# A change to a kernel

A Trainium2 kernel in raw Bass for eight cores. Each change is traced through the code before it is run; then its result is given, and at the end why.

## The inputs

From the reference program:

~~~python
D_MODEL = 1024
BATCH = 8
SEQ = 2048
DEPTH = 1
ATTN_HEADS = 8
HEAD_DIM = 64
ATTN_WIDTH = ATTN_HEADS * HEAD_DIM
MOBA_BLOCK = 256
MOBA_TOPK = 3
ROPE_THETA = 500000.0
ROPE_DIM = HEAD_DIM // 4
QUERY_CHUNK = 16
POOL_WINDOWS = (2, 4, 8, 16)
POOL_GROUPS = len(POOL_WINDOWS)
POOL_GROUP_WIDTH = 128
POOL_WIDTH = POOL_GROUPS * POOL_GROUP_WIDTH
D_FF = 4 * D_MODEL
IN_WIDTH = 3 * ATTN_WIDTH + POOL_WIDTH + 2 * D_MODEL
RMS_EPS = 1e-6
kernel_name = "hybrid_moba_multiscale_pool_gated_block"
def setup_inputs(seed: int = 0) -> dict:
    key = jax.random.key(seed)
    ks = jax.random.split(key, 14)
    f32 = jnp.float32
    def nrm(k, shape, fan_in):
        return jax.random.normal(k, shape, f32) * (fan_in ** -0.5)
    x = jax.random.normal(ks[0], (BATCH, SEQ, D_MODEL), f32)
    norm_mix = 1.0 + 0.02 * jax.random.normal(ks[1], (DEPTH, D_MODEL), f32)
    w_in = nrm(ks[2], (DEPTH, D_MODEL, IN_WIDTH), D_MODEL)
    q_norm = 1.0 + 0.02 * jax.random.normal(ks[3], (DEPTH, HEAD_DIM), f32)
    k_norm = 1.0 + 0.02 * jax.random.normal(ks[4], (DEPTH, HEAD_DIM), f32)
    w_pool_grp = nrm(ks[5], (DEPTH, POOL_GROUPS, POOL_GROUP_WIDTH, POOL_GROUP_WIDTH), POOL_GROUP_WIDTH)
    pool_scale = 1.0 + 0.02 * jax.random.normal(ks[6], (DEPTH, POOL_WIDTH), f32)
    w_up_attn = nrm(ks[7], (DEPTH, ATTN_WIDTH, D_MODEL), ATTN_WIDTH)
    w_up_pool = nrm(ks[8], (DEPTH, POOL_WIDTH, D_MODEL), POOL_WIDTH)
    w_out = nrm(ks[9], (DEPTH, D_MODEL, D_MODEL), D_MODEL)
    norm_mlp = 1.0 + 0.02 * jax.random.normal(ks[10], (DEPTH, D_MODEL), f32)
    w_ff1 = nrm(ks[11], (DEPTH, D_MODEL, D_FF), D_MODEL)
    w_ff2 = nrm(ks[12], (DEPTH, D_FF, D_MODEL), D_FF)
    return {"x": x, "norm_mix": norm_mix, "w_in": w_in, "q_norm": q_norm, "k_norm": k_norm,
            "w_pool_grp": w_pool_grp, "pool_scale": pool_scale, "w_up_attn": w_up_attn,
            "w_up_pool": w_up_pool, "w_out": w_out, "norm_mlp": norm_mlp,
            "w_ff1": w_ff1, "w_ff2": w_ff2}
~~~

## The kernel

This version passes the check below. Parts that the changes do not touch are left out, as marked.

~~~python
import numpy as np
from contextlib import ExitStack
import concourse.bass as bass
import concourse.mybir as mybir
from concourse.bass_utils import run_bass_kernel_spmd
F32 = mybir.dt.float32
BF16 = mybir.dt.bfloat16
AF = mybir.ActivationFunctionType
ALU = mybir.AluOpType
AX = mybir.AxisListType
S = 2048
D = 1024
NT = 16
H = 8
DH = 64
NB = 8
NEG = -240000.0
EPS = 1e-6
N_CORES = 8
def build_nc():
    nc = bass.Bass("TRN2", target_bir_lowering=False)
    def din(name, shape):
        return nc.dram_tensor(name, list(shape), F32, kind="ExternalInput").ap()
# ... lines 24 to 29 left out
    w_out_d = din("w_out", [D, D])
    w_ff1_d = din("w_ff1", [D, 4096])
    w_ff2_d = din("w_ff2", [4096, D])
    c_small_d = din("c_small", [128, 24])
    gmlp_vec_d = din("gmlp_bc", [128, D])
    gmix_vec_d = din("gmix_vec", [1, D])
    c_gv_d = din("c_gv", [64])
    c_rope_d = din("c_rope", [128, NT * 32])
    c_band_d = din("c_band", [128, 12, 128])
    c_ind_d = din("c_ind", [4, 32, S])
    out_d = nc.dram_tensor("out", [S, D], F32, kind="ExternalOutput").ap()
    es = ExitStack()
    with es:
        RAWB = 103 * 2048 + 256
        raw = nc.alloc_sbuf_tensor("raw", [128, RAWB // 2], BF16)
        def view(off, shape, dt, p0=0):
            esz = 2 if dt == BF16 else 4
            n = 1
            for s_ in shape[1:]:
                n *= s_
            assert off % 4 == 0 and off + n * esz <= RAWB, (off, shape)
            v = raw[p0:p0 + shape[0], off // 2: off // 2 + n * esz // 2]
            if dt != BF16:
                v = v.bitcast(dt)
            if len(shape) == 3:
                v = v.rearrange("p (a b) -> p a b", a=shape[1])
            elif len(shape) == 4:
                v = v.rearrange("p (a b c) -> p a b c", a=shape[1], b=shape[2])
            return v
        KB = 1024
        A0 = 0
# ... lines 61 to 67 left out
        tri01 = view(A0 + 768, [128, 128], BF16)
        rope_t = view(A0 + 1024, [128, NT, 32], F32)
        rank_sb = view(A0 + 1024, [128, H, 8, 8], F32)
        small_c = view(A0 + 3072, [128, 24], F32)
        psc_c = small_c[:, 16:20]
        gcolT_q = small_c[:, 20:21]
        gcolT_k = small_c[:, 21:22]
        gv_qk = view(A0 + 3200, [128, 64], F32)
        gv_q = gv_qk[:, 0:32]
        gv_k = gv_qk[:, 32:64]
        eps_c = view(A0 + 3456, [128, 1], F32)
        ones_b = view(A0 + 3664, [128, 2], BF16)
        band = view(A0 + 3680, [128, 12, 128], BF16)
# ... lines 81 to 106 left out
        NXS = 4
        xslot = [view(D0 + 16 * KB + i * 4 * KB, [128, D], F32) for i in range(NXS)]
        NPT = 5
        PT = [view(D0 + 16 * KB + i * KB, [128, 512], BF16) for i in range(NPT)]
# ... lines 111 to 113 left out
        gmlp_bc = view(G0 + 1536, [128, D], F32)
# ... lines 115 to 125 left out
        rope_q = view(E0 + 20 * KB, [128, NT, 32], F32)
        rope_k = view(E0 + 22 * KB, [128, NT, 32], F32)
        NU = 8
# ... lines 129 to 143 left out
        banks = [es.enter_context(nc.psum_tensor("bank%d" % i, [128, 512], F32)) for i in range(8)]
        def bank_f(i):
            return banks[i][:, :]
        def bank_bf(i):
            return banks[i][:, :].bitcast(BF16)
        CG_Q, CG_K, CG_V, CG_U = 0, 1, 2, 3
        QVU = (CG_Q, CG_V, CG_U)
        SEM = {}
        def sem(name):
            SEM[name] = es.enter_context(nc.semaphore(name))
            return SEM[name]
# ... lines 155 to 164 left out
        s_gain, s_wgs, s_kmean, s_qevD, s_bevD = (sem("s_gain"), sem("s_wgs"), sem("s_kmean"), sem("s_qevD"),
                                                  sem("s_bevD"))
# ... lines 167 to 173 left out
        s_id = sem("s_id")
        s_vone, s_qz, s_rope, s_tri, s_maskP = sem("s_vone"), sem("s_qz"), sem("s_rope"), sem("s_tri"), sem("s_maskP")
        d_x = [sem("d_x%d" % i) for i in range(NXS)]
        d_gmix, d_small, d_gv, d_rope = sem("d_gmix"), sem("d_small"), sem("d_gv"), sem("d_rope")
        d_w = {cg: [sem("d_w%d_%d" % (cg, j)) for j in range(2)] for cg in (CG_Q, CG_V, CG_U)}
        d_wkf = [sem("d_wkf%d" % i) for i in range(4)]
        d_band, d_wg, d_wup, d_gmlp = sem("d_band"), sem("d_wg"), sem("d_wup"), sem("d_gmlp")
# ... lines 181 to 192 left out
            def __init__(self, engine):
                self.engine = engine
                self.passed = {}
            def wait_ge(self, s_, n):
                if n > self.passed.get(s_.name, 0):
                    self.engine.wait_ge(s_, n)
                    self.passed[s_.name] = n
        V_LAG, Q_LAG, U_LAG, NT_PE = 3, 7, 12, 9
        def normed_in(r):
            return [r + 3] if r + 3 < NT else []
        def transposed_in(r):
            return {4: [5, 6], 5: [7], 6: [8]}.get(r, [r + 1] if r < 4 else [])
        NR = NT + Q_LAG
        LAST_U = NR - 1 - U_LAG
        def has(n):
            return 0 <= n < NT
        def ktr_in(r):
            if r <= 8:
                return {3: [0], 4: [1], 5: [2, 3], 6: [4], 7: [5], 8: [6, 7]}.get(r, [])
            return [r - 1] if has(r - 1) else []
        jobs, norms, tps = [], [], []
        tps.append(("x", 0))
        for r in range(NR):
            if has(r):
                jobs.append((CG_K, r))
                norms.append((CG_K, r))
            for tt in transposed_in(r):
                tps.append(("x", tt))
            if has(r - V_LAG):
                jobs.append((CG_V, r - V_LAG))
            for tt in ktr_in(r):
                tps.append(("k", tt))
            if has(r - Q_LAG):
                jobs.append((CG_Q, r - Q_LAG))
                norms.append((CG_Q, r - Q_LAG))
# ... lines 228 to 233 left out
        LAST_B = LAST_U - 1
        NJ_MAIN = len(jobs)
        for tt in range(LAST_U + 1, NT):
# ... lines 237 to 240 left out
        TAIL = {0: [("U", 11)], 1: [("b", 10)], 2: [("U", 12)], 3: [("q", 15)], 4: [("U", 13)], 5: [("b", 11)],
                6: [("U", 14)], 7: [("b", 12)], 8: [("U", 15)], 9: [("b", 13)], 11: [("b", 14)], 13: [("b", 15)]}
        late_bank3 = [it_ for si_ in sorted(TAIL) for it_ in TAIL[si_] if it_[0] != "U"]
        def pj_bank(ji):
            return 4 + ji % 4 if ji < NJ_MAIN else 6 + (ji - NJ_MAIN) % 2
        def wait_pj_read(eng, ji):
            cg, tt = jobs[ji]
            if cg == CG_V:
                eng.wait_ge(s_vev, tt + 1)
            elif cg == CG_U:
                eng.wait_ge(s_uev, tt + 1)
            else:
                eng.wait_ge(s_sc, 3 * norm_of[jobs[ji]] + 3)
        def wait_q_ev(eng, tt):
            if tt < 8:
                eng.wait_ge(s_qevA, 2 * tt + 2)
            else:
                eng.wait_ge(s_qevD, 2 * (tt - 8) + 2)
        def wait_b_ev(eng, tt):
            if tt <= LAST_B:
                eng.wait_ge(s_bevA, tt + 1)
            else:
                eng.wait_ge(s_bevD, tt - LAST_B)
        def wait_tp_read(eng, what, tt):
            if what == "x":
                eng.wait_ge(s_xev, tt + 1)
            elif what == "k":
                eng.wait_ge(s_kev, tt + 1)
            elif what == "q":
                wait_q_ev(eng, tt)
            else:
                wait_b_ev(eng, tt)
        MISC = 3
# ... lines 274 to 283 left out
        NS = len(steps)
        LOOK = 4
# ... lines 286 to 293 left out
        def misc_free(x_):
            return all(abs(x_ - u_) > 2 for u_ in misc_used)
# ... lines 296 to 321 left out
        def wait_probs(eng, si):
            if si not in mask_on:
                eng.wait_ge(s_exp, si + 1)
            elif mask_on[si] == "pool":
                eng.wait_ge(s_maskP, mask_no[si])
            else:
                eng.wait_ge(s_maskD, mask_no[si])
        SL_D, SL_E, SL_C = 0, 1, 2
        N_ATT = 14
# ... lines 331 to 340 left out
        NU_ALL = len(units)
# ... lines 342 to 352 left out
        def slice_views(k):
            w_ = wsl[slot_of[k]]
            return (w_[:, 0:1024].rearrange("p (c n) -> p c n", c=8),
                    w_[:, 1024:2048].rearrange("p (c n) -> p c n", c=8),
                    w_[:, 2048:2560].rearrange("p (c n) -> p c n", c=4))
        G_START = 14
        n_chunks = 6 * N_ATT + 8
        G_STEP = (NS + 3.5 - G_START) / n_chunks
# ... lines 361 to 388 left out
        def ff2_pieces(fq, tg, i):
            if (fq, tg, i) == (3, 0, 3):
                return ((0, 512), (512, 768), (768, 1024))
            return ((0, 512), (512, 1024))
# ... lines 393 to 407 left out
        def wait_group(eng, n):
            eng.wait_ge(s_f1, ff_groups[:n].count("ff1"))
            eng.wait_ge(s_f2, ff_groups[:n].count("ff2"))
        def program_pe():
            e = nc.tensor
            pe = Stream(e)
            def x_transpose(tt):
                n = tp_of[("x", tt)]
                if n >= 3:
                    wait_tp_read(pe, *tps[n - 3])
                pe.wait_ge(s_id, 2)
                pe.wait_ge(s_mul, tt + 1)
                tps_ = bank_bf(n % 3)
                for c in range(8):
                    ins = e.transpose(out=tps_[:, c * 128:(c + 1) * 128], in_=hb0[tt % 3][:, c * 128:(c + 1) * 128],
                                      identity=ident_b)
                ins.then_inc(s_xT, 1)
            def project(cg, tt):
                ji = ji_of[(cg, tt)]
                bk = pj_bank(ji)
                if ji >= NJ_MAIN + 2:
                    wait_pj_read(pe, ji - 2)
                elif ji >= NJ_MAIN:
                    wait_pj_read(pe, max(j_ for j_ in range(NJ_MAIN) if pj_bank(j_) == bk))
                elif ji >= 4:
                    wait_pj_read(pe, ji - 4)
                if tt < NT_PE:
                    pe.wait_ge(s_xev, tt + 1)
                else:
                    pe.wait_ge(d_trd[tt % 3], 16 * ((tt - NT_PE) // 3 + 1))
                for q in range(4):
                    if cg == CG_K:
                        pe.wait_ge((s_wkA, s_wkD)[q % 2], q // 2 + 1)
                    else:
                        pe.wait_ge(d_w[cg][q // 2], 16)
                    if ji == 0 and q == 2:
                        x_transpose(1)
                    for c in range(2 * q, 2 * q + 2):
                        ins = e.matmul(bank_f(bk), lhsT=hT[:, c, tt * 128:(tt + 1) * 128], rhs=wqkvu[cg][:, c, :],
                                       start=(c == 0), stop=(c == 7))
                ins.then_inc(s_pj, 1)
            def k_transpose(tt):
                n = tp_of[("k", tt)]
                if n >= 3:
                    wait_tp_read(pe, *tps[n - 3])
                sl = norm_of[(CG_K, tt)]
                pe.wait_ge(s_const, 2)
                pe.wait_ge(s_rope, 4 * sl + 4)
                tps_ = bank_bf(n % 3)[:, 0:512]
                for pr in range(4):
                    e.transpose(out=tps_[:, pr * 128:(pr + 1) * 128], in_=qtok[sl % 3][:, pr * 128:(pr + 1) * 128],
                                identity=ident_b)
                for pr in range(4):
                    ins = e.matmul(ksum_ps[:, pr, tt, :], lhsT=qtok[sl % 3][:, pr * 128:(pr + 1) * 128], rhs=ones_b,
                                   start=True, stop=True)
                ins.then_inc(s_ktr, 1)
            def q_transpose(tt, bk):
                sl = norm_of[(CG_Q, tt)]
                pe.wait_ge(s_rope, 4 * sl + 4)
                tps_ = bank_bf(bk)[:, 0:512]
                for pr in range(4):
                    ins = e.transpose(out=tps_[:, pr * 128:(pr + 1) * 128],
                                      in_=qtok[sl % 3][:, pr * 128:(pr + 1) * 128], identity=ident_b)
                ins.then_inc(s_qtr, 1)
            def band_mm(tt, bk):
                pe.wait_ge(d_band, 16)
                pe.wait_ge(s_uev, tt + 1)
                for g in range(4):
                    kind = 2 if tt == 0 else 0
                    ins = e.matmul(bank_f(bk)[:, g * 128:(g + 1) * 128], lhsT=u_sb[tt % NU][:, g * 128:(g + 1) * 128],
                                   rhs=band[:, g * 3 + kind, :], start=True, stop=True)
                    if tt > 0:
                        ins = e.matmul(bank_f(bk)[:, g * 128:g * 128 + 16],
                                       lhsT=u_sb[(tt - 1) % NU][:, g * 128:(g + 1) * 128],
                                       rhs=band[:, g * 3 + 1, 0:16], start=False, stop=True, skip_group_check=True)
                ins.then_inc(s_band, 1)
            pe.wait_ge(s_const, 3)
            pe.wait_ge(d_gmix, 16)
            for hf in range(2):
                e.matmul(bank_f(6 + hf), lhsT=ones_row, rhs=gmix_row[:, hf * 512:(hf + 1) * 512], start=True,
                         stop=True).then_inc(s_gmm0, 1)
            x_transpose(0)
            for r in range(NR):
                if has(r):
                    project(CG_K, r)
                if r > 0:
                    for tt in transposed_in(r):
                        x_transpose(tt)
                if has(r - V_LAG):
                    project(CG_V, r - V_LAG)
                for tt in ktr_in(r):
                    k_transpose(tt)
                if has(r - Q_LAG):
                    project(CG_Q, r - Q_LAG)
                if has(r - Q_LAG - 1):
                    n = tp_of[("q", r - Q_LAG - 1)]
                    wait_tp_read(pe, *tps[n - 3])
                    q_transpose(r - Q_LAG - 1, n % 3)
                if has(r - U_LAG):
                    project(CG_U, r - U_LAG)
                if has(r - U_LAG - 1):
                    n = tp_of[("b", r - U_LAG - 1)]
                    wait_tp_read(pe, *tps[n - 3])
                    band_mm(r - U_LAG - 1, n % 3)
            def late_item(what, tt):
# ... lines 513 to 567 left out
            def wait_misc(kind, k):
                n = misc_seq.index((kind, k))
                if n == 0:
                    wait_tp_read(pe, *late_bank3[-1])
                elif misc_seq[n - 1][0] == "sel":
                    pe.wait_ge(s_gcp, misc_seq[n - 1][1] + 1)
                else:
                    pe.wait_ge(s_bcp, 2 * misc_seq[n - 1][1] + 2)
            def gate_scores(k):
                tt = 8 + k
                wait_misc("sel", k)
                pe.wait_ge(s_kmean, 2)
                wait_q_ev(pe, tt)
                for h in range(H):
                    ins = e.matmul(gate_ps[:, h, :], lhsT=qTz[:, h, tt * 128:(tt + 1) * 128], rhs=kmeanT[:, h // 2, :],
                                   start=True, stop=True)
                ins.then_inc(s_gmm, 1)
            def bias_transpose(k):
                wait_misc("tr", k)
                pe.wait_ge(s_b8, 2 * k + 2)
                e.transpose(out=bank_bf(MISC)[:, 0:128], in_=bias8[k % 2], identity=ident_b).then_inc(s_gtr, 1)
            def gate_mm(m, which, bk, cs, done):
                fc, tg = units[m]
                k = use_of[units[m]]
                w_ = slice_views(k)[which]
                pe.wait_ge(d_sl[slot_of[k]], 16 * load_no[k])
                for c in cs:
                    ins = e.matmul(bank_f(bk), lhsT=w_[:, c, :], rhs=hT[:, c, tg * 512:(tg + 1) * 512],
                                   start=(c == 0), stop=(c == 7))
                if cs[-1] == 7:
                    ins.then_inc(done, 1)
            def up_attn_mm(m, bk):
                fc, tg = units[m]
                w_ = slice_views(use_of[units[m]])[2]
                pe.wait_ge(d_oT[0], 32 * (tg + 1))
                pe.wait_ge(d_oT[1], 32 * (tg + 1))
                for c in range(4):
                    ins = e.matmul(bank_f(bk), lhsT=w_[:, c, :], rhs=o_attnT[:, c, tg * 512:(tg + 1) * 512],
                                   start=(c == 0), stop=(c == 3))
                ins.then_inc(s_ua, 1)
            def up_pool_mm(m, bk):
                fc, tg = units[m]
                pe.wait_ge(s_wpe0, 4)
                pe.wait_ge(s_wpe1, 4)
                wait_b_ev(pe, 4 * tg + 3)
                for g in range(4):
                    ins = e.matmul(bank_f(bk), lhsT=Wp[:, g, fc * 128:(fc + 1) * 128],
                                   rhs=pooledT[:, g, tg * 512:(tg + 1) * 512], start=(g == 0), stop=(g == 3))
                ins.then_inc(s_up, 1)
# ... lines 617 to 730 left out
        def program_act():
            e = nc.scalar
            act = Stream(e)
            def x_square(tt):
                act.wait_ge(d_x[tt % NXS], 16 * (tt // NXS + 1))
                act.wait_ge(s_xsq, tt)
                e.activation(out=junk, in_=xslot[tt % NXS], func=AF.Square,
                             accum_out=ss1[:, tt:tt + 1]).then_inc(s_xsq, 1)
                act.wait_ge(s_xsq, tt + 1)
                e.activation(out=rstd1[:, tt:tt + 1], in_=ss1[:, tt:tt + 1], func=AF.Sqrt, scale=1.0 / D,
                             bias=eps_c[:, 0:1]).then_inc(s_xrt, 1)
            def qk_square(cg, tt):
                n = norm_of[(cg, tt)]
                ji = ji_of[(cg, tt)]
                act.wait_ge(s_red, n - 1)
                act.wait_ge(s_pj, ji + 1)
                e.activation(out=sq_sb[n % 2], in_=bank_f(pj_bank(ji)), func=AF.Square).then_inc(s_sq, 1)
            def qk_root(cg, tt):
                n = norm_of[(cg, tt)]
                if n >= 4:
                    act.wait_ge(s_sc, 3 * (n - 4) + 3)
                act.wait_ge(s_red, n + 1)
                e.activation(out=stat_b[n % 4], in_=stat_a[n % 4], func=AF.Sqrt, scale=1.0 / DH,
                             bias=eps_c[:, 0:1]).then_inc(s_root, 1)
            def v_evict(tt):
                ji = ji_of[(CG_V, tt)]
                act.wait_ge(s_pj, ji + 1)
                e.activation(out=v_aug[:, tt, :, 0:64], in_=bank_f(pj_bank(ji)).rearrange("p (h d) -> p h d", h=H),
                             func=AF.Copy).then_inc(s_vev, 1)
            def k_evict(tt):
                act.wait_ge(s_gain, 3)
                act.wait_ge(s_ktr, tt + 1)
                e.activation(out=kT[:, :, tt * 128:(tt + 1) * 128],
                             in_=bank_bf(tp_of[("k", tt)] % 3)[:, 0:512].rearrange("p (a b) -> p a b", a=4),
                             func=AF.Copy, scale=gcolT_k[:, 0:1]).then_inc(s_kev, 1)
            def q_evict(tt):
                act.wait_ge(s_gain, 6)
                act.wait_ge(s_qz, 4)
                act.wait_ge(s_qtr, tt + 1)
                tps3 = bank_bf(tp_of[("q", tt)] % 3)[:, 0:512].rearrange("p (a b) -> p a b", a=4)
                for p0, h0 in ((0, 0), (64, 1)):
                    e.activation(out=qTz[p0:p0 + 64, h0:H:2, tt * 128:(tt + 1) * 128], in_=tps3[p0:p0 + 64],
                                 func=AF.Copy, scale=gcolT_q[p0:p0 + 64, 0:1]).then_inc(s_qevA, 1)
            def u_evict(tt):
                ji = ji_of[(CG_U, tt)]
                if tt >= NU:
                    act.wait_ge(s_band, tt - NU + 2)
                act.wait_ge(s_pj, ji + 1)
                e.activation(out=u_sb[tt % NU], in_=bank_f(pj_bank(ji)), func=AF.Copy).then_inc(s_uev, 1)
            def band_evict(tt):
                act.wait_ge(s_band, tt + 1)
                e.activation(out=pooledT[:, :, tt * 128:(tt + 1) * 128],
                             in_=bank_f(tp_of[("b", tt)] % 3).rearrange("p (g t) -> p g t", g=4),
                             func=AF.Copy).then_inc(s_bevA, 1)
            def cast_keys(q):
                act.wait_ge(d_wkf[q], 16)
                e.activation(out=wqkvu[CG_K][:, 2 * q:2 * q + 2, :], in_=wk_f[q], func=AF.Copy).then_inc(s_wkA, 1)
            act.wait_ge(s_const, 1)
            e.activation(out=junk[:, 0:1], in_=eps_c, func=AF.Square).then_inc(s_tab, 1)
# ... lines 790 to 795 left out
            for r in range(NR):
                if has(r):
                    qk_square(CG_K, r)
                for tt in normed_in(r):
                    x_square(tt)
                if has(r):
                    qk_root(CG_K, r)
                if has(r - V_LAG):
                    v_evict(r - V_LAG)
                for tt in ktr_in(r):
                    k_evict(tt)
                if has(r - Q_LAG):
# ... lines 808 to 871 left out
        def program_dve():
            e = nc.vector
            dve = Stream(e)
            def x_scale(tt):
                dve.wait_ge(s_xrt, tt + 1)
                e.reciprocal(out=rstd1[:, tt:tt + 1], in_=rstd1[:, tt:tt + 1]).then_inc(s_xrc, 1)
                if tt >= 3:
                    if tt - 3 < NT_PE:
                        dve.wait_ge(s_xT, tt - 2)
                    else:
                        dve.wait_ge(d_trd[tt % 3], 16 * ((tt - 3 - NT_PE) // 3 + 1))
                dve.wait_ge(s_gmev, 2)
                dve.wait_ge(s_xrc, tt + 1)
                e.scalar_tensor_tensor(out=hb0[tt % 3], in0=xslot[tt % NXS], scalar=rstd1[:, tt:tt + 1], in1=gmix_bc,
                                       op0=ALU.mult, op1=ALU.mult).then_inc(s_mul, 1)
            def x_evict(tt):
                dve.wait_ge(s_xT, tt + 1)
                e.tensor_copy(out=hT[:, :, tt * 128:(tt + 1) * 128],
                              in_=bank_bf(tp_of[("x", tt)] % 3).rearrange("p (c t) -> p c t", c=8)).then_inc(s_xev, 1)
            def qk_reduce(cg, tt):
                n = norm_of[(cg, tt)]
                dve.wait_ge(s_root, n - 3)
                dve.wait_ge(s_sq, n + 1)
                e.tensor_reduce(out=stat_a[n % 4], in_=sq_sb[n % 2].rearrange("p (h d) -> p h d", h=H), axis=AX.X,
                                op=ALU.add).then_inc(s_red, 1)
            def qk_scale(cg, tt):
                n = norm_of[(cg, tt)]
                bk = pj_bank(ji_of[(cg, tt)])
                ps3 = bank_f(bk).rearrange("p (h d) -> p h d", h=H)
                dve.wait_ge(s_root, n + 1)
                e.reciprocal(out=stat_b[n % 4], in_=stat_b[n % 4]).then_inc(s_sc, 1)
                dve.wait_ge(s_rope, 4 * (n - 1))
                dve.wait_ge(s_sc, 3 * n + 1)
                e.tensor_tensor(out=x16[n % 2], in0=ps3[:, :, 0:16],
                                in1=stat_b[n % 4].unsqueeze(2).to_broadcast([128, H, 16]),
                                op=ALU.mult).then_inc(s_sc, 1)
                if n >= 3:
                    cg_, tt_ = norms[n - 3]
                    dve.wait_ge(s_ktr if cg_ == CG_K else s_qtr, tt_ + 1)
                e.tensor_tensor(out=qtok[n % 3].rearrange("p (h d) -> p h d", h=H), in0=ps3,
                                in1=stat_b[n % 4].unsqueeze(2).to_broadcast([128, H, DH]),
                                op=ALU.mult).then_inc(s_sc, 1)
            def q_evict(tt, bk):
                dve.wait_ge(s_qz, 4)
                dve.wait_ge(s_qtr, tt + 1)
                tps3 = bank_bf(bk)[:, 0:512].rearrange("p (a b) -> p a b", a=4)
                for p0, h0 in ((0, 0), (64, 1)):
                    e.tensor_scalar(out=qTz[p0:p0 + 64, h0:H:2, tt * 128:(tt + 1) * 128], in0=tps3[p0:p0 + 64],
                                    scalar1=gcolT_q[p0:p0 + 64, 0:1], scalar2=None, op0=ALU.mult).then_inc(s_qevD, 1)
            def gains(is_k):
                gv, gc, rp = (gv_k, gcolT_k, rope_k) if is_k else (gv_q, gcolT_q, rope_q)
                dve.wait_ge(d_small, 16)
                e.memset(gc[0:16, :], 1.0).then_inc(s_gain, 1)
                e.memset(gc[64:80, :], 1.0).then_inc(s_gain, 1)
                dve.wait_ge(d_gv, 16)
                dve.wait_ge(d_rope, 16)
                e.tensor_tensor(out=rp, in0=rope_t, in1=gv.unsqueeze(1).to_broadcast([128, NT, 32]),
                                op=ALU.mult).then_inc(s_gain, 1)
            def scale_group_weight(g):
                dve.wait_ge(d_wg, 16)
                e.tensor_scalar(out=wgT[:, g, :], in0=wgT_f[:, g, :], scalar1=psc_c[:, g:g + 1], scalar2=None,
                                op0=ALU.mult).then_inc(s_wgs, 1)
            def key_means():
                ks3 = bank_f(3)[:, 0:128].rearrange("p (a n c) -> p a n c", a=4, n=NB)[:, :, :, 0:4:2]
                dve.wait_ge(s_ktr, NT)
                e.tensor_reduce(out=ksum_sb, in_=ks3, axis=AX.X, op=ALU.add).then_inc(s_kmean, 1)
                dve.wait_ge(s_kmean, 1)
                e.tensor_scalar(out=kmeanT, in0=ksum_sb, scalar1=gcolT_k[:, 0:1], scalar2=1.0 / 256.0, op0=ALU.mult,
                                op1=ALU.mult).then_inc(s_kmean, 1)
            e.memset(eps_c, EPS).then_inc(s_const, 1)
            e.memset(ones_b, 1.0).then_inc(s_const, 1)
# ... lines 943 to 948 left out
            dve.wait_ge(d_wkf[1], 16)
            e.tensor_copy(out=wqkvu[CG_K][:, 2:4, :], in_=wk_f[1]).then_inc(s_wkD, 1)
            x_scale(1)
            dve.wait_ge(d_wkf[3], 16)
            e.tensor_copy(out=wqkvu[CG_K][:, 6:8, :], in_=wk_f[3]).then_inc(s_wkD, 1)
            x_evict(1)
            x_scale(2)
            for r in range(NR):
                if r > 0:
                    for tt in transposed_in(r):
                        x_evict(tt)
                if has(r):
                    qk_reduce(CG_K, r)
                for tt in normed_in(r):
                    x_scale(tt)
                if has(r):
                    qk_scale(CG_K, r)
                if r == 1:
                    gains(True)
                if r == Q_LAG - 2:
                    gains(False)
                if r in (12, 13, 14, 15):
                    scale_group_weight(r - 12)
                if r == NT + 1:
# ... lines 973 to 1011 left out
            def bias_copy(k):
                tt = 8 + k
                tps_ = bank_bf(MISC)[:, 0:128]
                dve.wait_ge(s_gtr, k + 1)
                for p0, h0 in ((64, 0), (0, 1)):
                    e.tensor_copy(out=qTz[p0:p0 + 32, h0:H:2, tt * 128:(tt + 1) * 128],
                                  in_=tps_[p0:p0 + 32, :].unsqueeze(1).to_broadcast([32, 4, 128])).then_inc(s_bcp, 1)
# ... lines 1019 to 1032 left out
            def mul_attn(m, g_, bk):
                dve.wait_ge(s_ta, m + 1)
                dve.wait_ge(s_ua, m + 1)
                e.scalar_tensor_tensor(out=g_, in0=g_, scalar=1.0, in1=bank_f(bk), op0=ALU.add,
                                       op1=ALU.mult).then_inc(s_ma, 1)
            def mul_pool(m, g_, bk):
                dve.wait_ge(s_tp, m + 1)
                dve.wait_ge(s_up, m + 1)
                e.scalar_tensor_tensor(out=g_, in0=g_, scalar=1.0, in1=bank_f(bk), op0=ALU.add,
                                       op1=ALU.mult).then_inc(s_mp, 1)
            def merge_add(m, a_, p_):
                fc, tg = units[m]
                if m == 0:
                    dve.wait_ge(s_wp, 8)
                dve.wait_ge(s_pj, len(jobs))
                if tg >= 2:
                    dve.wait_ge(s_qk, NS)
                dve.wait_ge(s_ma, m + 1)
                dve.wait_ge(s_mp, m + 1)
                e.tensor_tensor(out=mT[tg][:, fc, :], in0=a_, in1=p_, op=ALU.add).then_inc(s_mT, 1)
# ... lines 1053 to 1112 left out
            for kind, fq, tg, ab in ff_seq:
# ... lines 1114 to 1135 left out
                for i in range(4):
                    tt = tg * 4 + i
                    for c0, c1 in ff2_pieces(fq, tg, i):
# ... lines 1139 to 1142 left out
                        e.scalar_tensor_tensor(out=dst, in0=bank_f(4 + f2 % 4)[:, 0:c1 - c0], scalar=r2sq[:, tt:tt + 1],
                                               in1=dst, op0=ALU.mult, op1=ALU.add).then_inc(s_f2e, 1)
                        f2 += 1
        def program_pool():
            e = nc.gpsimd
            pool = Stream(e)
            def load_weights(cg):
                for hf in range(2):
                    e.dma_start(out=wqkvu[cg][:, hf * 4:hf * 4 + 4, :],
                                in_=w_qvu_d[QVU.index(cg), hf]).then_inc(d_w[cg][hf], 16)
            def rope(cg, tt):
                n = norm_of[(cg, tt)]
                rp = rope_k if cg == CG_K else rope_q
                qt3 = qtok[n % 3].rearrange("p (h d) -> p h d", h=H)
                x_ = x16[n % 2]
                cs_b = rp[:, tt, 0:16].unsqueeze(1).to_broadcast([128, H, 16])
                sn_lo = rp[:, tt, 16:24].unsqueeze(1).to_broadcast([128, H, 8])
                sn_hi = rp[:, tt, 24:32].unsqueeze(1).to_broadcast([128, H, 8])
                pool.wait_ge(s_gain, 3 if cg == CG_K else 6)
                pool.wait_ge(s_rope, 4 * (n - 1))
                pool.wait_ge(s_sc, 3 * n + 2)
                e.tensor_tensor(out=rt1[n % 2], in0=x_, in1=cs_b, op=ALU.mult).then_inc(s_rope, 1)
                e.tensor_tensor(out=rt2[n % 2][:, :, 0:8], in0=x_[:, :, 8:16], in1=sn_lo,
                                op=ALU.mult).then_inc(s_rope, 1)
                e.tensor_tensor(out=rt2[n % 2][:, :, 8:16], in0=x_[:, :, 0:8], in1=sn_hi,
                                op=ALU.mult).then_inc(s_rope, 1)
                pool.wait_ge(s_sc, 3 * n + 3)
                pool.wait_ge(s_rope, 4 * n + 3)
                e.tensor_tensor(out=qt3[:, :, 0:16], in0=rt1[n % 2], in1=rt2[n % 2], op=ALU.add).then_inc(s_rope, 1)
            def load_indicators(hf):
                p0, p1 = 2 * hf, 2 * hf + 2
                ind_r = c_ind_d[p0:p1].rearrange("a r s -> r a s")
                pool.wait_ge(d_kT2[hf], 16)
                e.dma_start(out=kT[64:96, p0:p1, :], in_=ind_r).then_inc(d_ind[hf], 16)
                e.dma_start(out=kT2[0:32, p0:p1, :], in_=ind_r).then_inc(d_ind[hf], 16)
            def load_slice(k):
                e.dma_start(out=wsl[slot_of[k]], in_=w_slice_d[uses[k]]).then_inc(d_sl[slot_of[k]], 16)
# ... lines 1180 to 1185 left out
                e.memset(qTz[:, h:h + 2, :].bitcast(F32), 0.0).then_inc(s_qz, 1)
            pool.wait_ge(d_wkf[3], 16)
            load_weights(CG_V)
            for r in range(NR):
                if has(r):
                    rope(CG_K, r)
                if r == 1:
# ... lines 1193 to 1197 left out
                elif r == 8:
                    e.dma_start(out=band, in_=c_band_d).then_inc(d_band, 16)
                elif r == 9:
                    e.dma_start(out=wgT_f, in_=w_grpT_d).then_inc(d_wg, 16)
# ... lines 1202 to 1258 left out
            def load_ff(fq, which, hf, q):
                s = fq % 2
                dst, src = (ffw1[s], w_ff1_v) if which == 1 else (ffw2[s], w_ff2_v)
                r0 = 2 * q + (fq * 8 if which == 2 else 0)
                c0 = hf * 512 + (fq * 1024 if which == 1 else 0)
                e.dma_start(out=dst[:, 2 * q:2 * q + 2, hf * 512:(hf + 1) * 512],
                            in_=src[:, r0:r0 + 2, c0:c0 + 512]).then_inc((d_ff1 if which == 1 else d_ff2)[s][hf], 16)
# ... lines 1266 to 1277 left out
        def program_sp():
            e = nc.sync
            sp = Stream(e)
            def load_x(tt):
                if tt >= NXS:
                    sp.wait_ge(s_mul, tt - NXS + 1)
                e.dma_start(out=xslot[tt % NXS], in_=x_d[tt * 128:(tt + 1) * 128, :]).then_inc(d_x[tt % NXS], 16)
            e.dma_start(out=gmix_row, in_=gmix_vec_d).then_inc(d_gmix, 16)
            load_x(0)
            for q in range(4):
                e.dma_start(out=wk_f[q], in_=w_k_d[q]).then_inc(d_wkf[q], 16)
                if q == 1:
                    load_x(1)
            load_x(2)
            load_x(3)
            e.dma_start(out=small_c, in_=c_small_d).then_inc(d_small, 16)
            e.dma_start(out=gv_qk, in_=c_gv_d.partition_broadcast(128)).then_inc(d_gv, 16)
            e.dma_start(out=rope_t, in_=c_rope_d.rearrange("p (t n) -> p t n", t=NT)).then_inc(d_rope, 16)
            for tt in range(NT):
                if tt + NXS < NT:
                    load_x(tt + NXS)
                if tt >= NT_PE:
                    sp.wait_ge(s_mul, tt + 1)
                    e.dma_start_transpose(out=hT[:, :, tt * 128:(tt + 1) * 128],
                                          in_=hb0[tt % 3]).then_inc(d_trd[tt % 3], 16)
            for hf in range(2):
                if hf == 0:
                    sp.wait_ge(s_kev, NT)
                    sp.wait_ge(s_pj, ji_of[(CG_K, NT - 1)] + 1)
                else:
                    sp.wait_ge(s_pj, ji_of[(CG_V, NT - 1)] + 1)
                e.dma_start(out=kT2[:, 2 * hf:2 * hf + 2, :], in_=kT[:, 2 * hf:2 * hf + 2, :]).then_inc(d_kT2[hf], 16)
            for qb in range(NB):
                sp.wait_ge(s_qtr, NT)
                sp.wait_ge(s_ot, 3 * qb + 3)
                for ql in range(2):
                    c0 = qb * 256 + ql * 128
                    e.dma_start_transpose(out=o_attnT[:, :, c0:c0 + 128], in_=o_tok[qb % 2][:, ql, :]).then_inc(d_oT[qb % 2], 16)
            x1_next = 0
            def load_x1(k):
                tt = P5_ORDER[k]
                if k >= 8:
                    sp.wait_ge(d_x1[k % 8], 16)
                e.dma_start(out=x1[:, tt, :], in_=x_d[tt * 128:(tt + 1) * 128, :]).then_inc(d_x1[k % 8], 16)
            sp.wait_ge(s_pv, NS)
# ... lines 1323 to 1381 left out
    rope = np.concatenate([cos, cos, -sin, sin], axis=1).astype(np.float32)
    rope = np.ascontiguousarray(rope.reshape(NT, 128, 32).transpose(1, 0, 2).reshape(128, NT * 32))
    band = np.zeros((128, 12, 128), dtype=np.float32)
# ... lines 1385 to 1396 left out
_CACHE = {}
def kernel(x, norm_mix, w_in, q_norm, k_norm, w_pool_grp, pool_scale, w_up_attn, w_up_pool,
# ... lines 1399 to 1401 left out
    rope, band = _host_consts()
    gq, gk = f(q_norm)[0], f(k_norm)[0]
    small = np.zeros((128, 24), dtype=np.float32)
    small[:, 16:20] = f(pool_scale)[0].reshape(4, 128).T
    small[:, 20] = np.concatenate([gq, gq])
    small[:, 21] = np.concatenate([gk, gk])
    gv = np.concatenate([gq[0:16], gq[8:16], gq[0:8], gk[0:16], gk[8:16], gk[0:8]]).astype(np.float32)
    w_in0 = f(w_in)[0]
    w_qkvu = w_in0[:, 0:2048].reshape(8, 128, 4, 512).transpose(2, 1, 0, 3)
# ... lines 1411 to 1416 left out
    shared = {
        "w_k": np.ascontiguousarray(w_qkvu[1].reshape(128, 4, 2, 512).transpose(1, 0, 2, 3)),
        "w_qvu": np.ascontiguousarray(w_qkvu[[0, 2, 3]].reshape(3, 128, 2, 4, 512).transpose(0, 2, 1, 3, 4)),
        "w_slice": np.ascontiguousarray(np.concatenate([w_ga, w_gp, w_ua], axis=2)),
        "w_grpT": np.ascontiguousarray(f(w_pool_grp)[0].transpose(2, 0, 1)),
        "w_up_pool": f(w_up_pool)[0], "w_out": f(w_out)[0], "w_ff1": f(w_ff1)[0], "w_ff2": f(w_ff2)[0],
        "c_small": small, "c_gv": gv, "gmlp_bc": np.ascontiguousarray(np.broadcast_to(f(norm_mlp)[0], (128, D))),
        "gmix_vec": f(norm_mix)[0:1],
        "c_rope": rope, "c_band": band,
        "c_ind": ind4,
    }
    if "nc" not in _CACHE:
# ... lines 1429 to 1438 left out
~~~

## The check

Each version is built for the chip and then run in the instruction-level simulator with its race detector on. The run must end, and the outputs must be finite and agree with the reference within bounds. A version can fail by a data race, a semaphore race, a deadlock, NaN or inf, wrong values, a read of memory that it has not written, or a refusal by the build. The simulator fills memory that was never written with NaN and refuses most reads of bytes that still belong to an earlier tile.

## Change 1, to the kernel above

~~~diff
--- before.py
+++ after.py
@@ -30,11 +30,9 @@
     w_out_d = din("w_out", [D, D])
     w_ff1_d = din("w_ff1", [D, 4096])
     w_ff2_d = din("w_ff2", [4096, D])
-    c_small_d = din("c_small", [128, 24])
     gmlp_vec_d = din("gmlp_bc", [128, D])
     gmix_vec_d = din("gmix_vec", [1, D])
-    c_gv_d = din("c_gv", [64])
-    c_rope_d = din("c_rope", [128, NT * 32])
+    c_tok_d = din("c_tok", [128, NT * 32 + 24 + 64])
     c_band_d = din("c_band", [128, 12, 128])
     c_ind_d = din("c_ind", [4, 32, S])
     out_d = nc.dram_tensor("out", [S, D], F32, kind="ExternalOutput").ap()
@@ -68,11 +66,12 @@
         tri01 = view(A0 + 768, [128, 128], BF16)
         rope_t = view(A0 + 1024, [128, NT, 32], F32)
         rank_sb = view(A0 + 1024, [128, H, 8, 8], F32)
+        tok_c = view(A0 + 1024, [128, NT * 32 + 24 + 64], F32)
         small_c = view(A0 + 3072, [128, 24], F32)
         psc_c = small_c[:, 16:20]
         gcolT_q = small_c[:, 20:21]
         gcolT_k = small_c[:, 21:22]
-        gv_qk = view(A0 + 3200, [128, 64], F32)
+        gv_qk = view(A0 + 3168, [128, 64], F32)
         gv_q = gv_qk[:, 0:32]
         gv_k = gv_qk[:, 32:64]
         eps_c = view(A0 + 3456, [128, 1], F32)
@@ -174,7 +173,7 @@
         s_id = sem("s_id")
         s_vone, s_qz, s_rope, s_tri, s_maskP = sem("s_vone"), sem("s_qz"), sem("s_rope"), sem("s_tri"), sem("s_maskP")
         d_x = [sem("d_x%d" % i) for i in range(NXS)]
-        d_gmix, d_small, d_gv, d_rope = sem("d_gmix"), sem("d_small"), sem("d_gv"), sem("d_rope")
+        d_gmix, d_tok = sem("d_gmix"), sem("d_tok")
         d_w = {cg: [sem("d_w%d_%d" % (cg, j)) for j in range(2)] for cg in (CG_Q, CG_V, CG_U)}
         d_wkf = [sem("d_wkf%d" % i) for i in range(4)]
         d_band, d_wg, d_wup, d_gmlp = sem("d_band"), sem("d_wg"), sem("d_wup"), sem("d_gmlp")
@@ -197,11 +196,13 @@
                 if n > self.passed.get(s_.name, 0):
                     self.engine.wait_ge(s_, n)
                     self.passed[s_.name] = n
-        V_LAG, Q_LAG, U_LAG, NT_PE = 3, 7, 12, 9
+        LEAD, Q_LAG, U_LAG, NT_PE = 4, 7, 12, 9
         def normed_in(r):
-            return [r + 3] if r + 3 < NT else []
+            return NORMED.get(r, [r + 3] if r + 3 < NT else [])
         def transposed_in(r):
-            return {4: [5, 6], 5: [7], 6: [8]}.get(r, [r + 1] if r < 4 else [])
+            return {4: [5, 6], 5: [7], 6: [8]}.get(r, [r + 1] if r < LEAD else [])
+        def values_in(r):
+            return VALS.get(r, [r - 1] if r > LEAD and r - 1 < NT else [])
         NR = NT + Q_LAG
         LAST_U = NR - 1 - U_LAG
         def has(n):
@@ -210,18 +211,23 @@
             if r <= 8:
                 return {3: [0], 4: [1], 5: [2, 3], 6: [4], 7: [5], 8: [6, 7]}.get(r, [])
             return [r - 1] if has(r - 1) else []
+        NORMED = {1: [], 2: [], 3: [4, 5, 6]}
+        VALS = {3: [0, 1, 2], 4: [3]}
         jobs, norms, tps = [], [], []
         tps.append(("x", 0))
         for r in range(NR):
             if has(r):
                 jobs.append((CG_K, r))
                 norms.append((CG_K, r))
+            for tt in values_in(r):
+                jobs.append((CG_V, tt))
+            if r == LEAD - 1:
+                tps.append(("k", 0))
             for tt in transposed_in(r):
                 tps.append(("x", tt))
-            if has(r - V_LAG):
-                jobs.append((CG_V, r - V_LAG))
-            for tt in ktr_in(r):
-                tps.append(("k", tt))
+            if r != LEAD - 1:
+                for tt in ktr_in(r):
+                    tps.append(("k", tt))
             if has(r - Q_LAG):
                 jobs.append((CG_Q, r - Q_LAG))
                 norms.append((CG_Q, r - Q_LAG))
@@ -440,8 +446,8 @@
                         pe.wait_ge((s_wkA, s_wkD)[q % 2], q // 2 + 1)
                     else:
                         pe.wait_ge(d_w[cg][q // 2], 16)
-                    if ji == 0 and q == 2:
-                        x_transpose(1)
+                    if cg == CG_K and tt < LEAD - 1 and q == 2:
+                        x_transpose(tt + 1)
                     for c in range(2 * q, 2 * q + 2):
                         ins = e.matmul(bank_f(bk), lhsT=hT[:, c, tt * 128:(tt + 1) * 128], rhs=wqkvu[cg][:, c, :],
                                        start=(c == 0), stop=(c == 7))
@@ -490,13 +496,20 @@
             for r in range(NR):
                 if has(r):
                     project(CG_K, r)
-                if r > 0:
+                if r == LEAD - 1:
+                    project(CG_V, 0)
+                    project(CG_V, 1)
+                    k_transpose(0)
+                    x_transpose(LEAD)
+                    for tt in values_in(r)[2:]:
+                        project(CG_V, tt)
+                if r >= LEAD:
                     for tt in transposed_in(r):
                         x_transpose(tt)
-                if has(r - V_LAG):
-                    project(CG_V, r - V_LAG)
-                for tt in ktr_in(r):
-                    k_transpose(tt)
+                    for tt in values_in(r):
+                        project(CG_V, tt)
+                    for tt in ktr_in(r):
+                        k_transpose(tt)
                 if has(r - Q_LAG):
                     project(CG_Q, r - Q_LAG)
                 if has(r - Q_LAG - 1):
@@ -758,13 +771,13 @@
                 e.activation(out=v_aug[:, tt, :, 0:64], in_=bank_f(pj_bank(ji)).rearrange("p (h d) -> p h d", h=H),
                              func=AF.Copy).then_inc(s_vev, 1)
             def k_evict(tt):
-                act.wait_ge(s_gain, 3)
+                act.wait_ge(d_tok, 16)
                 act.wait_ge(s_ktr, tt + 1)
                 e.activation(out=kT[:, :, tt * 128:(tt + 1) * 128],
                              in_=bank_bf(tp_of[("k", tt)] % 3)[:, 0:512].rearrange("p (a b) -> p a b", a=4),
                              func=AF.Copy, scale=gcolT_k[:, 0:1]).then_inc(s_kev, 1)
             def q_evict(tt):
-                act.wait_ge(s_gain, 6)
+                act.wait_ge(d_tok, 16)
                 act.wait_ge(s_qz, 4)
                 act.wait_ge(s_qtr, tt + 1)
                 tps3 = bank_bf(tp_of[("q", tt)] % 3)[:, 0:512].rearrange("p (a b) -> p a b", a=4)
@@ -796,12 +809,18 @@
             for r in range(NR):
                 if has(r):
                     qk_square(CG_K, r)
-                for tt in normed_in(r):
-                    x_square(tt)
+                if r != LEAD - 1:
+                    for tt in normed_in(r):
+                        x_square(tt)
+                else:
+                    x_square(LEAD)
                 if has(r):
                     qk_root(CG_K, r)
-                if has(r - V_LAG):
-                    v_evict(r - V_LAG)
+                if r == LEAD - 1:
+                    for tt in normed_in(r)[1:]:
+                        x_square(tt)
+                for tt in values_in(r):
+                    v_evict(tt)
                 for tt in ktr_in(r):
                     k_evict(tt)
                 if has(r - Q_LAG):
@@ -913,26 +932,20 @@
                                 op=ALU.mult).then_inc(s_sc, 1)
             def q_evict(tt, bk):
                 dve.wait_ge(s_qz, 4)
+                dve.wait_ge(d_tok, 16)
                 dve.wait_ge(s_qtr, tt + 1)
                 tps3 = bank_bf(bk)[:, 0:512].rearrange("p (a b) -> p a b", a=4)
                 for p0, h0 in ((0, 0), (64, 1)):
                     e.tensor_scalar(out=qTz[p0:p0 + 64, h0:H:2, tt * 128:(tt + 1) * 128], in0=tps3[p0:p0 + 64],
                                     scalar1=gcolT_q[p0:p0 + 64, 0:1], scalar2=None, op0=ALU.mult).then_inc(s_qevD, 1)
-            def gains(is_k):
-                gv, gc, rp = (gv_k, gcolT_k, rope_k) if is_k else (gv_q, gcolT_q, rope_q)
-                dve.wait_ge(d_small, 16)
-                e.memset(gc[0:16, :], 1.0).then_inc(s_gain, 1)
-                e.memset(gc[64:80, :], 1.0).then_inc(s_gain, 1)
-                dve.wait_ge(d_gv, 16)
-                dve.wait_ge(d_rope, 16)
-                e.tensor_tensor(out=rp, in0=rope_t, in1=gv.unsqueeze(1).to_broadcast([128, NT, 32]),
-                                op=ALU.mult).then_inc(s_gain, 1)
             def scale_group_weight(g):
                 dve.wait_ge(d_wg, 16)
+                dve.wait_ge(d_tok, 16)
                 e.tensor_scalar(out=wgT[:, g, :], in0=wgT_f[:, g, :], scalar1=psc_c[:, g:g + 1], scalar2=None,
                                 op0=ALU.mult).then_inc(s_wgs, 1)
             def key_means():
                 ks3 = bank_f(3)[:, 0:128].rearrange("p (a n c) -> p a n c", a=4, n=NB)[:, :, :, 0:4:2]
+                dve.wait_ge(d_tok, 16)
                 dve.wait_ge(s_ktr, NT)
                 e.tensor_reduce(out=ksum_sb, in_=ks3, axis=AX.X, op=ALU.add).then_inc(s_kmean, 1)
                 dve.wait_ge(s_kmean, 1)
@@ -953,20 +966,32 @@
             e.tensor_copy(out=wqkvu[CG_K][:, 6:8, :], in_=wk_f[3]).then_inc(s_wkD, 1)
             x_evict(1)
             x_scale(2)
+            qk_reduce(CG_K, 0)
+            for tt in range(2, LEAD):
+                x_evict(tt)
+                for t2 in normed_in(tt - 2):
+                    x_scale(t2)
             for r in range(NR):
-                if r > 0:
+                if r >= LEAD:
                     for tt in transposed_in(r):
                         x_evict(tt)
-                if has(r):
+                if r == 0:
+                    qk_reduce(CG_K, 1)
+                elif r < LEAD - 1 or LEAD < r and has(r):
+                    qk_reduce(CG_K, r + 1 if r < LEAD - 1 else r)
+                elif r == LEAD:
                     qk_reduce(CG_K, r)
-                for tt in normed_in(r):
-                    x_scale(tt)
+                if r >= LEAD:
+                    for tt in normed_in(r):
+                        x_scale(tt)
+                if r == LEAD - 1:
+                    x_scale(LEAD)
                 if has(r):
                     qk_scale(CG_K, r)
-                if r == 1:
-                    gains(True)
-                if r == Q_LAG - 2:
-                    gains(False)
+                if r == LEAD - 1:
+                    x_evict(LEAD)
+                    for tt in normed_in(r)[1:]:
+                        x_scale(tt)
                 if r in (12, 13, 14, 15):
                     scale_group_weight(r - 12)
                 if r == NT + 1:
@@ -1158,7 +1183,7 @@
                 cs_b = rp[:, tt, 0:16].unsqueeze(1).to_broadcast([128, H, 16])
                 sn_lo = rp[:, tt, 16:24].unsqueeze(1).to_broadcast([128, H, 8])
                 sn_hi = rp[:, tt, 24:32].unsqueeze(1).to_broadcast([128, H, 8])
-                pool.wait_ge(s_gain, 3 if cg == CG_K else 6)
+                pool.wait_ge(s_gain, 1 if cg == CG_K else 2)
                 pool.wait_ge(s_rope, 4 * (n - 1))
                 pool.wait_ge(s_sc, 3 * n + 2)
                 e.tensor_tensor(out=rt1[n % 2], in0=x_, in1=cs_b, op=ALU.mult).then_inc(s_rope, 1)
@@ -1169,6 +1194,11 @@
                 pool.wait_ge(s_sc, 3 * n + 3)
                 pool.wait_ge(s_rope, 4 * n + 3)
                 e.tensor_tensor(out=qt3[:, :, 0:16], in0=rt1[n % 2], in1=rt2[n % 2], op=ALU.add).then_inc(s_rope, 1)
+            def gains(is_k):
+                gv, rp = (gv_k, rope_k) if is_k else (gv_q, rope_q)
+                pool.wait_ge(d_tok, 16)
+                e.tensor_tensor(out=rp, in0=rope_t, in1=gv.unsqueeze(1).to_broadcast([128, NT, 32]),
+                                op=ALU.mult).then_inc(s_gain, 1)
             def load_indicators(hf):
                 p0, p1 = 2 * hf, 2 * hf + 2
                 ind_r = c_ind_d[p0:p1].rearrange("a r s -> r a s")
@@ -1186,6 +1216,8 @@
                 e.memset(qTz[:, h:h + 2, :].bitcast(F32), 0.0).then_inc(s_qz, 1)
             pool.wait_ge(d_wkf[3], 16)
             load_weights(CG_V)
+            gains(True)
+            gains(False)
             for r in range(NR):
                 if has(r):
                     rope(CG_K, r)
@@ -1280,6 +1312,7 @@
             sp = Stream(e)
             def load_x(tt):
                 if tt >= NXS:
+                    sp.wait_ge(d_w[CG_V][0], 16)
                     sp.wait_ge(s_mul, tt - NXS + 1)
                 e.dma_start(out=xslot[tt % NXS], in_=x_d[tt * 128:(tt + 1) * 128, :]).then_inc(d_x[tt % NXS], 16)
             e.dma_start(out=gmix_row, in_=gmix_vec_d).then_inc(d_gmix, 16)
@@ -1290,9 +1323,7 @@
                     load_x(1)
             load_x(2)
             load_x(3)
-            e.dma_start(out=small_c, in_=c_small_d).then_inc(d_small, 16)
-            e.dma_start(out=gv_qk, in_=c_gv_d.partition_broadcast(128)).then_inc(d_gv, 16)
-            e.dma_start(out=rope_t, in_=c_rope_d.rearrange("p (t n) -> p t n", t=NT)).then_inc(d_rope, 16)
+            e.dma_start(out=tok_c, in_=c_tok_d).then_inc(d_tok, 16)
             for tt in range(NT):
                 if tt + NXS < NT:
                     load_x(tt + NXS)
@@ -1403,8 +1434,9 @@
     gq, gk = f(q_norm)[0], f(k_norm)[0]
     small = np.zeros((128, 24), dtype=np.float32)
     small[:, 16:20] = f(pool_scale)[0].reshape(4, 128).T
-    small[:, 20] = np.concatenate([gq, gq])
-    small[:, 21] = np.concatenate([gk, gk])
+    ones = np.ones(16, dtype=np.float32)
+    small[:, 20] = np.concatenate([ones, gq[16:], ones, gq[16:]])
+    small[:, 21] = np.concatenate([ones, gk[16:], ones, gk[16:]])
     gv = np.concatenate([gq[0:16], gq[8:16], gq[0:8], gk[0:16], gk[8:16], gk[0:8]]).astype(np.float32)
     w_in0 = f(w_in)[0]
     w_qkvu = w_in0[:, 0:2048].reshape(8, 128, 4, 512).transpose(2, 1, 0, 3)
@@ -1420,9 +1452,10 @@
         "w_slice": np.ascontiguousarray(np.concatenate([w_ga, w_gp, w_ua], axis=2)),
         "w_grpT": np.ascontiguousarray(f(w_pool_grp)[0].transpose(2, 0, 1)),
         "w_up_pool": f(w_up_pool)[0], "w_out": f(w_out)[0], "w_ff1": f(w_ff1)[0], "w_ff2": f(w_ff2)[0],
-        "c_small": small, "c_gv": gv, "gmlp_bc": np.ascontiguousarray(np.broadcast_to(f(norm_mlp)[0], (128, D))),
+        "c_tok": np.ascontiguousarray(np.concatenate([rope, small, np.broadcast_to(gv, (128, 64))], axis=1)),
+        "gmlp_bc": np.ascontiguousarray(np.broadcast_to(f(norm_mlp)[0], (128, D))),
         "gmix_vec": f(norm_mix)[0:1],
-        "c_rope": rope, "c_band": band,
+        "c_band": band,
         "c_ind": ind4,
     }
     if "nc" not in _CACHE:
~~~

### Trace

1. The diff, in order.
 - Inputs: `c_small`, `c_gv`, `c_rope` become one `c_tok` [128, 600].
 - Views: `tok_c` at A0+1024; `gv_qk` moves from 3200 to 3168.
 - Semaphores: `d_small, d_gv, d_rope` become `d_tok`.
 - Schedule: `LEAD`, `NORMED`, `VALS`, `values_in`; new `jobs` and `tps` order.
 - PE: `x_transpose(tt + 1)` inside K0, K1, K2; round 3 written out.
 - ACT: evictions wait on `d_tok`; x squares and V evictions move.
 - DVE: `gains` removed, `d_tok` waits added, evict/reduce/scale reordered.
 - Pool: takes `gains`; rope thresholds become 1 and 2.
 - SP: `load_x` gains a wait on `d_w[CG_V][0]`; three loads become one.
 - Host: ones folded into the gain columns; `c_tok` built.

2. Bytes of the merged constant. 512+24+64 = 600 fp32 = 2400 B, so `tok_c` covers 1024..3424. `rope_t` is 1024..3072, `small_c` 3072..3168, `gv_qk` 3168..3424. `eps_c` at 3456 is clear. Host concatenation order is rope, small, gv, which matches, and both DMA sides are [128, 600]. The columns are 16 ones, 48 gains, 16 ones, 48 gains: what the removed memsets on 0:16 and 64:80 produced.

3. Who reads `tok_c`, and behind what? ACT `k_evict`/`q_evict`, DVE `q_evict`, `scale_group_weight`, `key_means` and Pool `gains` each wait `d_tok` 16. Rope reads `rp` behind `s_gain`, incremented 1 then 2 by Pool alone: K needs 1 and Q needs 2, matching the call order True, False. Removed semaphore names do not occur in the remaining printed lines.

4. Does `rank_sb`, aliasing `rope_t`, now race with Pool's read in `gains`? `rope(CG_Q, 0)` waits `s_gain` 2 before it increments `s_rope`, and DVE's `qk_scale` waits on later `s_rope` values long before gating. If DVE writes `rank_sb` there, it is ordered. The writer itself is in left-out `gate_select`.

5. Pool `gains` writes `rope_k` and `rope_q` earlier than DVE did, behind only `d_wkf[3]` and `d_tok`. Operands are SBUF fp32 with the same kind of broadcast as rope, so Pool may execute them. Could E0+20 KB..24 KB hold prelude data such as `wk_f`, still being cast? That view's offset is left out, so this remains unconfirmed; no printed line shows an overlap.

6. The lists. Jobs: K0 K1 K2 K3 V0 V1 V2 K4 V3 K5 V4 K6 V5 K7 V6 Q0 ... V15 in round 16. VALS gives 0,1,2 then 3, and the default gives r-1 from round 5 to 16, so each V appears once. `tps`: x0 x1 x2 x3 k0 x4 x5 x6 k1 x7 k2 k3 x8 k4. PE: x0 before the loop, x1/x2/x3 inside K0/K1/K2, then round 3 K3 V0 V1 k0 x4 V2, round 4 K4 x5 x6 V3 k1. Both lists match the issue order, so indices, banks and `s_pj`/`s_vev` counts agree.

7. Rounds 0 to 2 for a deadlock. DVE prelude: x_scale(2), reduce K0, evict x2, scale x3, evict x3. Reduce K0 needs `s_sq` 1, from K0, whose last wait `s_wkD` 2 was produced earlier by DVE. Evict x2 needs x2 inside K1, which needs `s_xev` 2 and `s_mul` 3: both earlier. Scale x3 needs ACT x_square(3), which stands before root K0. x3 inside K2 needs `s_xev` 3 and `s_mul` 4. DVE then does reduce K1/scale K0, reduce K2/scale K1, reduce K3/scale K2. Square K3 needs `s_red` 2 and K3's `s_pj` 4; root K2 precedes it on ACT and needs `s_red` 3, given by round 1. Scale K2 needs `s_rope` 4, from Pool rope K0 after `gains`. No cycle.

8. Is an open matmul group in K1 or K2 damaged by the transpose inside it? K1 is in bank 5, x2 in bank 2; K2 in bank 6, x3 in bank 0. By the Trainium skill's PSUM page, flag clearing is per bank and quadrant, so the groups stand. Bank 0 waits `s_xev` 1 through `tps[0]`. Bank 6's gain broadcast was consumed before `s_mul` via `s_gmev` 2.

9. Round 3. V0 (job 4) waits `s_sc` 3, V1 `s_sc` 6: both given. k0 (n=4) waits x1's evict and `s_rope` 4. DVE x_scale(4) waits ACT x_square(4), placed before root K3; its load waits `d_w[CG_V][0]`, issued by Pool before `gains`, and `s_mul` 1. Scale K3 then waits `s_ktr` 1, and k0 precedes x4 on PE; x4's `s_mul` 5 comes from x_scale(4), which precedes scale K3 on DVE. V2 waits `s_sc` 9, from round 2. Evict x4, scales 5 and 6 follow ACT squares 5 and 6, which stand before the V evictions. hb0 reuse waits `s_xT` 3 and 4. No cycle.

10. Round 4. K4 (job 7) waits `s_sc` 12 and `s_xev` 5. x6 (n=7) waits k0's `s_kev` 1; ACT reaches it after V0..V2 evictions, all already issued on PE. V3 waits `s_vev` 1, k1 waits x4's evict and `s_rope` 8. DVE scale K4 waits `s_ktr` 2, which PE reaches after V3 without needing scale K4. Fine.

11. Rounds 5 to 8. K5/V4 wait `s_vev` 2 and 3; k3 (n=11) waits `s_kev` 2 from ACT round 4. K6 waits `s_sc` 15; k4 waits `s_kev` 3. K7 waits `s_sc` 18, Q0 waits `s_sc` 21. All come from earlier positions.

12. Statistics buffers. The K reduces run 0,1,2,3 early, then one per round from 4; round 3 has none and none is lost. `sq_sb` is held by `s_red >= n-1`, `stat_a` by `s_root >= n-3`, `stat_b` by `s_sc`.

13. Last rounds. V15 moves from round 18 to 16; from round 19 job indices are as before and NJ_MAIN stays 59, so tail banks keep their mapping. U5 (round 17) waits V15's eviction from round 16. SP's second kT2 copy waits V15's `s_pj` and follows the `s_kev` 16 wait. For r above 16 `has(r)` skips the reduce.

14. SP's new wait: Pool issues V weights after `d_wkf[3]`, which SP issued earlier; no cycle. x slots remain behind `s_mul`.

15. Weighing. No printed path fails. The riskiest new access is Pool's early write of `rope_k`/`rope_q`; its readers are closed by `s_gain`, while earlier tenants of those bytes cannot be inspected. A race there is the residual possibility. The forecast is a pass.

Verdict before the run: it passes the check (chance of passing: 79 in 100).

### Result

The version passed the check. It also gave the right result on a Trainium2 chip.

## Why change 1 passed

A near version failed with a data race:

~~~text
RaceCondition: Serialization hazard (Pool instruction with Q7 core 4 writing SBUF partitions 64-79 then Pool instruction with Q7 core 0 writing SBUF partitions 64-79): the earlier instruction is Pool instruction #11 and engine Pool is only synchronized with Pool instructions through #5 when the current instruction issues; two Q7 cores both reading, or both writing, the same 16 SBUF partitions at the same time can corrupt data and hang the Pool engine (seen on trn2 hardware). Make the Pool engine wait for the earlier instruction's completion before it issues the current one.
Earlier instruction:
[cut]
~~~

From that version to this one (the hunks that bear on the fault; 5 others are left out):

~~~diff
--- before.py
+++ after.py
@@ -1193,8 +1196,6 @@
                 e.tensor_tensor(out=qt3[:, :, 0:16], in0=rt1[n % 2], in1=rt2[n % 2], op=ALU.add).then_inc(s_rope, 1)
             def gains(is_k):
-                gv, gc, rp = (gv_k, gcolT_k, rope_k) if is_k else (gv_q, gcolT_q, rope_q)
+                gv, rp = (gv_k, rope_k) if is_k else (gv_q, rope_q)
                 pool.wait_ge(d_tok, 16)
-                e.memset(gc[0:16, :], 1.0).then_inc(s_gain, 1)
-                e.memset(gc[64:80, :], 1.0).then_inc(s_gain, 1)
                 e.tensor_tensor(out=rp, in0=rope_t, in1=gv.unsqueeze(1).to_broadcast([128, NT, 32]),
                                 op=ALU.mult).then_inc(s_gain, 1)
@@ -1434,6 +1435,7 @@
     small = np.zeros((128, 24), dtype=np.float32)
     small[:, 16:20] = f(pool_scale)[0].reshape(4, 128).T
-    small[:, 20] = np.concatenate([gq, gq])
-    small[:, 21] = np.concatenate([gk, gk])
+    ones = np.ones(16, dtype=np.float32)
+    small[:, 20] = np.concatenate([ones, gq[16:], ones, gq[16:]])
+    small[:, 21] = np.concatenate([ones, gk[16:], ones, gk[16:]])
     gv = np.concatenate([gq[0:16], gq[8:16], gq[0:8], gk[0:16], gk[8:16], gk[0:8]]).astype(np.float32)
     w_in0 = f(w_in)[0]
~~~

The easiest place to break is `gains` on Pool. The passing `gains` issues one operation over all 128 partitions from partition 0, so core k works on partitions 16k to 16k+15, as the printed full-width `qTz` memsets do. The host supplies the ones: `small[:, 20] = np.concatenate([ones, gq[16:], ones, gq[16:]])`, and column 21 likewise. No short Pool write is needed.

The near version kept `e.memset(gc[64:80, :], 1.0)` on Pool. Q7 cores are counted from the operand's start partition, so core 0 writes 64-79 there, while core 4 writes them in a full-width instruction. The message names exactly that pair of cores and gives the deciding rule: two cores must not write the same 16 partitions at once, and Pool must first wait for the earlier completion. Between the `qTz` memsets and `gains`, the printed waits are `pool.wait_ge(d_wkf[3], 16)` and `pool.wait_ge(d_tok, 16)`. Both count DMAs that SP issued behind no wait, so neither orders Pool behind itself; the message has it synchronized only through #5. Instruction #11 is likely one of the `qTz` memsets; its text is cut. The memset of `gc[0:16, :]` starts at 0 and keeps core 0 on 0-15.

The kernel before the change ran these memsets on DVE, so no Q7 core was involved.

The trace in hindsight. The forecast was right. Step 2 came nearest: the host columns replace the memsets on 0:16 and 64:80. The recount agrees on the 2400 bytes, the job and `tps` lists, the round 3 to 8 waits and NJ_MAIN 59. The trace did not ask which Q7 core serves which partitions once `gains` moved to Pool; step 5 tested only operand type and memory. Steps 4, 5 and 15 rested on left-out lines: the `rank_sb` writer and earlier tenants of the rope buffers. The simulator run reported no race there; the chip run adds a right result, not a proof of order.

To carry over. When work moves from DVE to Pool, map each Pool operand's start partition to its Q7 cores, and check that a short write starting above 0 waits for earlier full-width Pool writes to complete.
